# A change to a kernel

A Trainium2 kernel in raw Bass. Each change is traced through the code before it is run; then its result is given, and at the end why.

## The inputs

From the reference program:

~~~python
D_MODEL = 1024
BATCH = 1
SEQ = 256
DEPTH = 1
ATTN_HEAD_DIM = 64
ATTN_Q_HEADS = 16
ATTN_KV_HEADS = 2
ATTN_GROUP = ATTN_Q_HEADS // ATTN_KV_HEADS
ATTN_WIDTH = ATTN_Q_HEADS * ATTN_HEAD_DIM
ATTN_KV_WIDTH = ATTN_KV_HEADS * ATTN_HEAD_DIM
WINDOW = 128
ATTN_BLOCK = 128
HGRN_EXPAND = 128
HGRN_HEADS = D_MODEL // HGRN_EXPAND
HGRN_K = HGRN_EXPAND
HGRN_V = D_MODEL // HGRN_HEADS
HGRN_KEY_WIDTH = HGRN_HEADS * HGRN_K
HGRN_WIDTH = HGRN_HEADS * HGRN_V
CHUNK = 64
FFN_HIDDEN = -(-(8 * D_MODEL) // (3 * 256)) * 256
EPS = 1e-6
NEG_INF = -1e30
IN_SPLITS = (ATTN_WIDTH, ATTN_KV_WIDTH, ATTN_KV_WIDTH,
             HGRN_KEY_WIDTH, HGRN_KEY_WIDTH, HGRN_WIDTH, HGRN_WIDTH,
             D_MODEL, D_MODEL)
IN_WIDTH = sum(IN_SPLITS)
D_MIX = D_MODEL
SSD_WIDTH = D_MIX // 2
ATTN_WIDTH_2 = D_MIX - SSD_WIDTH
SSD_HEAD_DIM = 64
SSD_HEADS = SSD_WIDTH // SSD_HEAD_DIM
SSD_GROUPS = 2
SSD_HPG = SSD_HEADS // SSD_GROUPS
SSD_STATE = 128
SSD_CONV = 4
SSD_CHUNK = CHUNK
def setup_inputs(seed=0):
    out = dict(first_inputs(seed))
    for name, value in second_inputs(seed + 1).items():
        if name != "x":
            out[name + "_2"] = value
    return out
def setup_inputs(seed=0):
    import zlib
    import numpy as np
    out = dict(_drawn_inputs(seed))
    spreads = {}
    factors = {'b_in': 5.032,
     'attn_sinks': 8.0,
     'hgrn_lb_logits': 8.0,
     'hgrn_norm_g': 3.268,
     'norm_mix_w_2': 2.731,
     'ssd_conv_b_2': 8.0,
     'ssd_norm_w_2': 3.632,
     'norm_ffn_w_2': 3.052,
     'd_skip_2': 21.665}
    for name, (base, spread) in spreads.items():
        noise = np.random.default_rng([zlib.crc32(name.encode()), seed]).standard_normal(out[name].shape)
        drawn = base * np.exp(spread * noise) if base else spread * noise
        out[name] = __import__('jax').numpy.asarray(drawn.astype(out[name].dtype))
    for name, factor in factors.items():
        out[name] = (out[name] * factor).astype(out[name].dtype)
    return out
~~~

## The kernel

This version passes the check below. Parts that the changes do not touch are left out, as marked.

~~~python
from contextlib import ExitStack
import concourse.bass as bass
from concourse import mybir
F32 = mybir.dt.float32
F32R = mybir.dt.float32r
BF16 = mybir.dt.bfloat16
U32 = mybir.dt.uint32
ACT = mybir.ActivationFunctionType
ALU = mybir.AluOpType
AX_X = mybir.AxisListType.X
P = 128
D = 1024
KD = D // P
T = 256
TB = T // P
DH = 64
C = 64
FF = 2816
KF = FF // P
EPS = 1e-6
NEG = -1e30
NRAW, NHL = 4, 3
AHEAD = NHL - 1
KP = 4
W = 512
PAR = {}
NPAR = 0
for _name, _n in (("norm_mix_g", 8), ("b_in", 58), ("lb0", 8), ("lb1", 8), ("hgrn_norm_g", 8),
                  ("norm_ffn_g", 8), ("norm_final_g", 8), ("c", 8), ("norm_mix_w_2", 8), ("b_ada", 48),
                  ("conv_w", 32), ("conv_b", 8), ("d_skip", 4), ("ssd_norm_w", 4), ("norm_ffn_w_2", 8),
                  ("ffn_conv_w", 132), ("final_norm_w", 8), ("sinks", 16), ("dt_bias", 8), ("a_log", 8)):
    PAR[_name] = (NPAR, _n)
    NPAR += _n
def cm_tiles(n=4):
    return [("cm", m, m * P) for m in range(n)]
def tm_tiles(off, width):
    return [("tm", 2 + j, off, width, j) for j in range(TB)]
def group(weights, segments, tiles, evac, operand, kblocks=KD, kbase=0):
    parts = [(k, min(KP, kblocks - k)) for k in range(0, kblocks, KP)]
    return dict(w=weights, seg=segments, tiles=tiles, evac=evac, act=operand, parts=parts, kbase=kbase)
GROUPS = {}
for _i in range(2):
    for _name, _c in (("q", 0), ("hq", 1280), ("hf", 2304), ("hg", 4352), ("ga", 5376), ("gb", 6400)):
        GROUPS[f"{_name}{_i}"] = group("w_in", [(_c + _i * W, W)], cm_tiles(), "AAAA", "P1")
    GROUPS[f"hi{_i}"] = group("w_in", [(3328 + _i * W, W)], tm_tiles(0, W), "DD", "P1")
    GROUPS[f"ba{_i}"] = group("w_branch_attn", [(_i * W, W)], cm_tiles(), "DDDD", "PY")
    GROUPS[f"bh{_i}"] = group("w_branch_hgrn", [(_i * W, W)], cm_tiles(), "DDDD", "PY")
    GROUPS[f"out{_i}"] = group("w_out", [(_i * W, W)], cm_tiles(), "DDDD", "P1")
    GROUPS[f"down{_i}"] = group("w_ffn_down", [(_i * W, W)], cm_tiles(), "DDDD", "Z", KF)
    GROUPS[f"oo{_i}"] = group("w_out_2", [(_i * W, W)], cm_tiles(), "DDDD", "PY")
    GROUPS[f"dd{_i}"] = group("w_down_2", [(_i * W, W)], cm_tiles(), "DDDD", "Z", KF)
GROUPS["kv"] = group("w_in", [(1024, 256)], [("cm", 0, 0)] + tm_tiles(128, 128), "ADD", "P1")
NF = FF // 256
for _i in range(NF):
    GROUPS[f"f{_i}"] = group(("w_ffn_gate", "w_ffn_up"), [(_i * 256, 256), (_i * 256, 256)], cm_tiles(), "AADD", "P1")
    GROUPS[f"u{_i}"] = group("w_up_2", [(_i * 256, 256), (FF + _i * 256, 256)], cm_tiles(), "AAAA", "P1")
for _name, _c in (("z", 0), ("xs", 512), ("bc", 1024), ("q2", 1544), ("k2", 2056)):
    GROUPS[_name] = group("w_in_2", [(_c, W)], cm_tiles(), "AAAA", "P1")
GROUPS["v2"] = group("w_in_2", [(2568, W)], tm_tiles(0, W), "DD", "P1")
UNITS = [(1, 0, 0, 8, 1), (1, 0, 8, 8, 1), (1, 1, 0, 4, 2), (1, 1, 4, 4, 2), (1, 1, 8, 4, 2), (1, 1, 12, 4, 2),
         (2, 0, 0, 8, 1), (2, 1, 0, 4, 2), (2, 1, 4, 4, 2)]
NU1 = 6
WITH_ADA = [(_n, _i) for _n in ("q0", "q1") for _i in range(2)]
WITH_ADA += [(_n, 0) for _n in ("bh0", "bh1", "out0", "out1")] + [(f"f{_i}", 0) for _i in range(NF)]
WITH_ADA += [("down0", 0), ("down0", 2), ("down0", 4), ("down1", 0), ("down1", 2)]
class Signals:
    pass
def timeline():
    tl = [("load_x",), ("norm", 0), ("vectors",)]
    ada = iter(range(24))
    later = []
    def gemm(name, *after):
        parts = len(GROUPS[name]["parts"])
        for i in range(parts):
            tl.append(("panel", name, i))
            tl.extend(later)
            later.clear()
            if (name, i) in WITH_ADA:
                j = next(ada)
                tl.append(("ada", j))
                if j % 2:
                    later.append(("ada_sum", j // 2))
            if i == parts - 1:
                tl.append(("evac", name))
                if name.rstrip("0123456789") in ("f", "u", "xs", "bc"):
                    later.append(("tail", name))
            if i < len(after):
                tl.extend(after[i])
    def X(u):
        return [("pv", u - 1)] * (u > 0) + [("scores", u)] * (u < NU1)
    def Y(u):
        return [("pt", u)] * (u < NU1) + [("yT", u - 1)] * (u > 0)
    gemm("q0", [], [("setup",)])
    gemm("q1")
    gemm("kv", [], X(0))
    gemm("ga0", Y(0), X(1))
    gemm("ga1", Y(1), X(2))
    gemm("hq0", Y(2), X(3))
    gemm("hf0", Y(3), X(4))
    gemm("hi0", Y(4), X(5) + [("hprep", 0, 0)])
    gemm("hg0", Y(5) + [("hprep", 0, 1)], X(6) + [("hprep", 0, 2)])
    gemm("gb0", Y(6) + [("hprep", 0, 3)], [])
    gemm("gb1", [("hA", 0)], [("hB", 0)])
    gemm("hq1", [("hC", 0), ("hD", 0)])
    gemm("hf1", [], [("hprep", 1, 0)])
    gemm("hi1", [("hprep", 1, 1)], [("hprep", 1, 2)])
    gemm("hg1", [("hprep", 1, 3)])
    gemm("ba0", [("hA", 1)], [("hB", 1)])
    gemm("ba1", [("hC", 1)], [("hsplit", 0), ("hD", 1), ("hsplit", 1)])
    gemm("bh0")
    gemm("bh1", [("merge", 0)], [("merge", 1)])
    gemm("out0")
    gemm("out1", [], [("norm", 1)])
    for i in range(NF):
        gemm(f"f{i}")
    gemm("down0")
    gemm("down1", [], [], [], [("mod",)], [], [("norm", 2)])
    assert next(ada, None) is None, "every panel of w_ada has its place"
    gemm("xs", [("h_final",)])
    gemm("bc", [("dt",)])
    gemm("q2", [], [("xdt",), ("sA", 0)])
    gemm("k2", [("sY", 0), ("sA", 1)], [("sY", 1), ("scores", 6)])
    gemm("v2", [("pt", 6)], [("pv", 6), ("scores", 7)])
    gemm("z", [("pt", 7), ("yT", 6)], [("pv", 7), ("scores", 8), ("snorm",)])
    gemm("oo0", [("pt", 8), ("yT", 7), ("pv", 8), ("yT", 8)])
    gemm("oo1", [], [("norm", 3)])
    for i in range(NF):
        gemm(f"u{i}")
    gemm("dd0")
    gemm("dd1", [("gain",)], [("turn",)], [], [], [], [("norm", 4), ("store",)])
    return tl
def build(nc, IN, out):
    TL = timeline()
    panels = [(e[1], e[2]) for e in TL if e[0] == "panel"]
    PIDX = {p: i for i, p in enumerate(panels)}
    stream = [("w", q) for q in range(AHEAD)]
    for e in TL:
        if e[0] == "panel" and PIDX[e[1:]] + AHEAD < len(panels):
            stream.append(("w", PIDX[e[1:]] + AHEAD))
        elif e[0] == "ada":
            stream.append(("ada", e[1]))
    SIDX = {s: i for i, s in enumerate(stream)}
    slot_loads, landed = [0] * NRAW, []
    for i, (kind, q) in enumerate(stream):
        slot_loads[i % NRAW] += 16 * (len(GROUPS[panels[q][0]]["seg"]) if kind == "w" else 1)
        landed.append(slot_loads[i % NRAW])
    with ExitStack() as ctx:
        on = Signals()
        on.a_exp = ctx.enter_context(nc.semaphore("a_exp"))
        on.abc_psum = ctx.enter_context(nc.semaphore("abc_psum"))
        on.ada_done = ctx.enter_context(nc.semaphore("ada_done"))
        on.ada_psum = ctx.enter_context(nc.semaphore("ada_psum"))
        on.adt = ctx.enter_context(nc.semaphore("adt"))
        on.bcast = ctx.enter_context(nc.semaphore("bcast"))
        on.bm_psum = ctx.enter_context(nc.semaphore("bm_psum"))
        on.cb = ctx.enter_context(nc.semaphore("cb"))
        on.cb_psum = ctx.enter_context(nc.semaphore("cb_psum"))
        on.consts = ctx.enter_context(nc.semaphore("consts"))
        on.conv0 = ctx.enter_context(nc.semaphore("conv0"))
        on.conv_done = ctx.enter_context(nc.semaphore("conv_done"))
        on.dsink = ctx.enter_context(nc.semaphore("dsink"))
        on.dt_abs = ctx.enter_context(nc.semaphore("dt_abs"))
        on.dt_e = ctx.enter_context(nc.semaphore("dt_e"))
        on.dt_ln = ctx.enter_context(nc.semaphore("dt_ln"))
        on.dt_psum = ctx.enter_context(nc.semaphore("dt_psum"))
        on.dtw_hi = ctx.enter_context(nc.semaphore("dtw_hi"))
        on.dtw_lo = ctx.enter_context(nc.semaphore("dtw_lo"))
        on.dve_step = ctx.enter_context(nc.semaphore("dve_step"))
        on.esink = ctx.enter_context(nc.semaphore("esink"))
        on.evac_act = ctx.enter_context(nc.semaphore("evac_act"))
        on.evac_dve = ctx.enter_context(nc.semaphore("evac_dve"))
        on.ext_done = ctx.enter_context(nc.semaphore("ext_done"))
        on.ext_out = ctx.enter_context(nc.semaphore("ext_out"))
        on.g_done = ctx.enter_context(nc.semaphore("g_done"))
        on.hE1 = ctx.enter_context(nc.semaphore("hE1"))
        on.hE2 = ctx.enter_context(nc.semaphore("hE2"))
        on.hE3 = ctx.enter_context(nc.semaphore("hE3"))
        on.hE4 = ctx.enter_context(nc.semaphore("hE4"))
        on.hE5 = ctx.enter_context(nc.semaphore("hE5"))
        on.hKk = ctx.enter_context(nc.semaphore("hKk"))
        on.hKp = ctx.enter_context(nc.semaphore("hKp"))
        on.hQp = ctx.enter_context(nc.semaphore("hQp"))
        on.hQq = ctx.enter_context(nc.semaphore("hQq"))
        on.hS = ctx.enter_context(nc.semaphore("hS"))
        on.h_final = ctx.enter_context(nc.semaphore("h_final"))
        on.hat = ctx.enter_context(nc.semaphore("hat"))
        on.hat_psum = ctx.enter_context(nc.semaphore("hat_psum"))
        on.hb_done = ctx.enter_context(nc.semaphore("hb_done"))
        on.hdl = ctx.enter_context(nc.semaphore("hdl"))
        on.hdm = ctx.enter_context(nc.semaphore("hdm"))
        on.hf_log = ctx.enter_context(nc.semaphore("hf_log"))
        on.hfin = ctx.enter_context(nc.semaphore("hfin"))
        on.hk_done = ctx.enter_context(nc.semaphore("hk_done"))
        on.hkt = ctx.enter_context(nc.semaphore("hkt"))
        on.hkt_psum = ctx.enter_context(nc.semaphore("hkt_psum"))
        on.hkv_psum = ctx.enter_context(nc.semaphore("hkv_psum"))
        on.hq_done = ctx.enter_context(nc.semaphore("hq_done"))
        on.hs_done = ctx.enter_context(nc.semaphore("hs_done"))
        on.hsh = ctx.enter_context(nc.semaphore("hsh"))
        on.in_R2 = ctx.enter_context(nc.semaphore("in_R2"))
        on.in_brow = ctx.enter_context(nc.semaphore("in_brow"))
        on.in_dtw = ctx.enter_context(nc.semaphore("in_dtw"))
        on.in_par = ctx.enter_context(nc.semaphore("in_par"))
        on.in_rel = ctx.enter_context(nc.semaphore("in_rel"))
        on.in_x = [ctx.enter_context(nc.semaphore(f"in_x{b}")) for b in range(4)]
        on.k2_half = ctx.enter_context(nc.semaphore("k2_half"))
        on.kz = ctx.enter_context(nc.semaphore("kz"))
        on.kz_zero = ctx.enter_context(nc.semaphore("kz_zero"))
        on.lb_diff = ctx.enter_context(nc.semaphore("lb_diff"))
        on.lb_sig = ctx.enter_context(nc.semaphore("lb_sig"))
        on.c_silu = ctx.enter_context(nc.semaphore("c_silu"))
        on.merged = ctx.enter_context(nc.semaphore("merged"))
        on.mh = ctx.enter_context(nc.semaphore("mh"))
        on.mixed = ctx.enter_context(nc.semaphore("mixed"))
        on.negb = ctx.enter_context(nc.semaphore("negb"))
        on.negmax = ctx.enter_context(nc.semaphore("negmax"))
        on.o_bcast = ctx.enter_context(nc.semaphore("o_bcast"))
        on.o_copy = ctx.enter_context(nc.semaphore("o_copy"))
        on.o_psum = ctx.enter_context(nc.semaphore("o_psum"))
        on.o_rt = ctx.enter_context(nc.semaphore("o_rt"))
        on.o_rd = ctx.enter_context(nc.semaphore("o_rd"))
        on.o_sq = ctx.enter_context(nc.semaphore("o_sq"))
        on.oss_psum = ctx.enter_context(nc.semaphore("oss_psum"))
        on.ot_done = ctx.enter_context(nc.semaphore("ot_done"))
        on.ot_psum = ctx.enter_context(nc.semaphore("ot_psum"))
        on.out_left = ctx.enter_context(nc.semaphore("out_left"))
        on.out_right = ctx.enter_context(nc.semaphore("out_right"))
        on.panel_done = ctx.enter_context(nc.semaphore("panel_done"))
        on.pool_step = ctx.enter_context(nc.semaphore("pool_step"))
        on.probs = ctx.enter_context(nc.semaphore("probs"))
        on.probs_part = ctx.enter_context(nc.semaphore("probs_part"))
        on.pt_done = ctx.enter_context(nc.semaphore("pt_done"))
        on.pt_part = ctx.enter_context(nc.semaphore("pt_part"))
        on.pt_psum = ctx.enter_context(nc.semaphore("pt_psum"))
        on.pv_done = ctx.enter_context(nc.semaphore("pv_done"))
        on.pv_psum = ctx.enter_context(nc.semaphore("pv_psum"))
        on.act_fetch = ctx.enter_context(nc.semaphore("act_fetch"))
        on.hg_done = ctx.enter_context(nc.semaphore("hg_done"))
        on.sq2_done = ctx.enter_context(nc.semaphore("sq2_done"))
        on.ms2_done = ctx.enter_context(nc.semaphore("ms2_done"))
        on.rt2_done = ctx.enter_context(nc.semaphore("rt2_done"))
        on.rd2_done = ctx.enter_context(nc.semaphore("rd2_done"))
        on.rt_done = ctx.enter_context(nc.semaphore("rt_done"))
        on.rd_done = ctx.enter_context(nc.semaphore("rd_done"))
        on.scores_done = ctx.enter_context(nc.semaphore("scores_done"))
        on.seg = ctx.enter_context(nc.semaphore("seg"))
        on.seg_exp = ctx.enter_context(nc.semaphore("seg_exp"))
        on.sig_part = ctx.enter_context(nc.semaphore("sig_part"))
        on.snh = ctx.enter_context(nc.semaphore("snh"))
        on.snorm_done = ctx.enter_context(nc.semaphore("snorm_done"))
        on.sq_sum = ctx.enter_context(nc.semaphore("sq_sum"))
        on.sq2_sum = ctx.enter_context(nc.semaphore("sq2_sum"))
        on.sq_done = ctx.enter_context(nc.semaphore("sq_done"))
        on.ss_done = ctx.enter_context(nc.semaphore("ss_done"))
        on.stored = ctx.enter_context(nc.semaphore("stored"))
        on.sy = ctx.enter_context(nc.semaphore("sy"))
        on.sy_psum = ctx.enter_context(nc.semaphore("sy_psum"))
        on.tile_done = ctx.enter_context(nc.semaphore("tile_done"))
        on.tmp_done = ctx.enter_context(nc.semaphore("tmp_done"))
        on.u_ready = ctx.enter_context(nc.semaphore("u_ready"))
        on.u_silu = ctx.enter_context(nc.semaphore("u_silu"))
        on.uconv0 = ctx.enter_context(nc.semaphore("uconv0"))
        on.uconv_done = ctx.enter_context(nc.semaphore("uconv_done"))
        on.uh_done = ctx.enter_context(nc.semaphore("uh_done"))
        on.ur_zero = ctx.enter_context(nc.semaphore("ur_zero"))
        on.w_hi = ctx.enter_context(nc.semaphore("w_hi"))
        on.w_lo = ctx.enter_context(nc.semaphore("w_lo"))
        on.x_done = ctx.enter_context(nc.semaphore("x_done"))
        on.x_psum = ctx.enter_context(nc.semaphore("x_psum"))
        on.xc_done = ctx.enter_context(nc.semaphore("xc_done"))
        on.xd = ctx.enter_context(nc.semaphore("xd"))
        on.xd_psum = ctx.enter_context(nc.semaphore("xd_psum"))
        on.xr_zero = ctx.enter_context(nc.semaphore("xr_zero"))
        on.yT_done = ctx.enter_context(nc.semaphore("yT_done"))
        on.yT_psum = ctx.enter_context(nc.semaphore("yT_psum"))
        on.yTh = ctx.enter_context(nc.semaphore("yTh"))
        on.yrt = ctx.enter_context(nc.semaphore("yrt"))
        on.yrd = ctx.enter_context(nc.semaphore("yrd"))
        on.ybcast = ctx.enter_context(nc.semaphore("ybcast"))
        on.ysq = ctx.enter_context(nc.semaphore("ysq"))
        on.yss = ctx.enter_context(nc.semaphore("yss"))
        on.ytmp = ctx.enter_context(nc.semaphore("ytmp"))
        on.yz = ctx.enter_context(nc.semaphore("yz"))
        on.z_silu = ctx.enter_context(nc.semaphore("z_silu"))
        on.z_ready = ctx.enter_context(nc.semaphore("z_ready"))
        on.zh_done = ctx.enter_context(nc.semaphore("zh_done"))
        on.zt_done = ctx.enter_context(nc.semaphore("zt_done"))
        on.raw = [ctx.enter_context(nc.semaphore(f"raw{i}")) for i in range(NRAW)]
        TILE, USED, EV = {}, {}, {}
# ... lines 290 to 311 left out
        def sb(name, shape, dt=F32):
            return ctx.enter_context(nc.sbuf_tensor(name, shape, dt))
# ... lines 314 to 319 left out
        SCRK = 70
        arena = sb("arena", [P, (16 + SCRK) * 256])
        base = nc.sbuf_base - (16 + SCRK) * 1024
        def at(name, kb, shape, dt):
            return nc.alloc_sbuf_tensor_at(name, shape, dt, offset=base + kb * 1024)
# ... lines 325 to 328 left out
        def scr(kb, *dims):
            n = 1
            for d in dims:
                n *= d
            v = arena[:, int((16 + kb) * 256):int((16 + kb) * 256) + n]
            if len(dims) == 1:
                return v
            names = "abc"[:len(dims)]
            return v.rearrange(f"p ({' '.join(names)}) -> p {' '.join(names)}", **dict(zip(names[1:], dims[1:])))
# ... lines 338 to 341 left out
        PR, PT, YT = scr(12, 8, P), scr(16, 8, P), scr(20, 512)
        hQp, hKp, hAT, hKT, hS = scr(0, 4, T), scr(4, 4, T), scr(8, 8, P), scr(12, TB, 512), scr(16, 3, 512)
        GA, GB = scr(22, KD, T), scr(30, KD, T)
# ... lines 345 to 347 left out
        XC, XR = scr(0, 8, T), scr(8, 4, T + 3)
        SG, CB, XD = scr(22, 4, 384), scr(28, 384), scr(30, TB, 512)
        sY, sZ, sT = scr(34, 4, T), scr(38, 4, T), scr(42, 4, T)
        q2, k2z, v2, R2 = scr(46, 4, T), scr(50, 8, T), scr(58, TB, 512), scr(62, 8, T)
        TG, ZT = scr(60, 2, T), scr(62, 2, T)
        UR, UC = scr(30, 4, T + 2), scr(36, 4, T)
        OT, OUT = scr(28, KD, T), scr(8, TB, D)
# ... lines 355 to 360 left out
        UT = sb("UT", [P, P], BF16)
        reset = sb("reset", [P, T], BF16)
        R0, R1, R2a, oR0, oR1 = (sb(n, [P, w]) for n, w in (("R0", TB), ("R1", TB), ("R2a", TB), ("oR0", 8), ("oR1", 8)))
        XS, XSS = sb("XS", [P, TB, 4]), sb("XSS", [P, TB])
# ... lines 365 to 368 left out
        lb, oml, lbd = (sb(n, [P, 8]) for n in ("lb", "oml", "lbd"))
        cact, mod = sb("cact", [P, 8]), sb("mod", [P, 48])
        am, af = sb("am", [P, 8]), sb("af", [P, 8])
        RM, NM, DS, ES, SU, RD = (sb(n, [P, 2, 8]) for n in ("RM", "NM", "DS", "ES", "SU", "RD"))
        E5 = sb("E5", [P, 4, 4])
        dtH, dtL = sb("dtH", [P, KD, 8], F32R), sb("dtL", [P, KD, 8], F32R)
        DT, DR, DA, DE, ADT = (sb(n, [P, TB, 8]) for n in ("DT", "DR", "DA", "DE", "ADT"))
        nega, Bs = sb("nega", [P, 8]), sb("Bs", [P, 6, 8])
        ext_dram = nc.dram_tensor("ext_dram", (8, 384), F32).ap()
        ps = ctx.enter_context(nc.psum_tensor("ps", [P, 8, 512], F32))
# ... lines 379 to 386 left out
        def pc(name, i=0, n=1):
            return par[:, PAR[name][0] + i:PAR[name][0] + i + n]
        FIRST_USE = ("q0", "ba0", "bh0", "out0", "f0", "down0", "xs", "oo0", "u0", "dd0")
        OPND = {"P1": (p1H, p1L), "PY": (pyH, pyL), "Z": (zH, zL)}
        def operand_ready(name, k):
# ... lines 392 to 401 left out
            if name[:2] == "dd":
                return on.z_ready, NF + k // 2 + 1
            return on.u_ready, 8 * ("q0", "f0", "xs", "u0").index(name) + k + 1
        def h_ready(n, k):
            if n == 0:
                return on.x_done, k + 1
            return EV[f"{('out', 'down', 'oo', 'dd')[n - 1]}{k // 4}", k % 4]
# ... lines 409 to 447 left out
                sp.wait_ge(on.out_left, j + 1)
                sp.wait_ge(on.out_right, j + 1)
                sp.dma_start(out[0, j * P:(j + 1) * P, :], OUT[:, j, :]).then_inc(on.stored, 16)
            sp.wait_ge(on.stored, 16 * TB)
        @block.gpsimd
        def _(pool):
            steps = [0]
            def step(ins):
                steps[0] += 1
                ins.then_inc(on.pool_step, 1)
                pool.wait_ge(on.pool_step, steps[0])
            def select(t, cond, fill, op=ALU.is_ge):
                base_, mult, stp = cond
                step(pool.affine_select(out=t, in_=t, compare_op=op, fill=fill, base=base_,
                                        pattern=[[stp, t.shape[-1]]], channel_multiplier=mult))
            step(pool.memset(eps[:], EPS))
            step(pool.memset(nega[:], 0.0))
            step(pool.memset(ident[:], 0.0))
            select(ident[:], (0, 1, -1), 1.0, ALU.not_equal)
            step(pool.memset(ones[:], 1.0))
            step(pool.memset(identb[:], 0.0))
            select(identb[:], (0, 1, -1), 1.0, ALU.not_equal)
            step(pool.memset(mask1[:], 0.0))
            select(mask1[:, 0:P], (-1, -1, 1), NEG)
            select(mask1[:, P:2 * P], (0, 1, -1), NEG)
            step(pool.memset(mask2[:], 0.0))
            step(pool.memset(mask2[0:C, C:P], NEG))
            step(pool.memset(reset[:], 1.0))
            step(pool.memset(reset[:, 0:T:C], 0.0))
            step(pool.memset(J[:], 0.0))
            select(J[:], (-(P - 1), 1, 1), 1.0, ALU.not_equal)
            step(pool.memset(UT[:], 1.0))
            select(UT[:], (0, -1, 1), 0.0)
            step(pool.tensor_copy(CL[:], UT[:]))
            step(pool.memset(CL[0:C, C:P], 0.0))
            step(pool.memset(SL[:], 1.0))
            select(SL[:], (-1, 1, -1), 0.0)
            step(pool.memset(OL[:], 0.0))
            step(pool.memset(OL[0:C, :], 1.0))
            step(pool.memset(M0[:], 0.0))
            step(pool.tensor_scalar(M0[:, 0:C], CL[:, 0:C], -1.0, None, ALU.mult))
            step(pool.memset(M1[:], 0.0))
            step(pool.tensor_scalar(M1[:, C:P], CL[:, C:P], -1.0, None, ALU.mult))
            step(pool.tensor_copy(M1[0:C, 0:C], SL[0:C, 0:C]))
            step(pool.tensor_copy(hmask[0:C, :], UT[0:C, 0:C]))
            step(pool.tensor_copy(hmask[C:P, :], UT[C:P, C:P]))
            pool.memset(fetch2[:], 0.0).then_inc(on.consts, 1)
            for e in TL:
                if e[0] == "norm" and e[1]:
                    n = e[1]
                    for k in range(1, 6):
                        pool.wait_ge(on.sq_done, 8 * n + k + 1)
                        ins = pool.tensor_tensor(SQ[:, 0], SQ[:, 0], SQ[:, k], ALU.add)
                        if k < 5:
                            step(ins)
                        if n == 2:
                            pool.wait_ge(on.sq2_done, k + 1)
                            ins2 = pool.tensor_tensor(SQ2[:, 0], SQ2[:, 0], SQ2[:, k], ALU.add)
                            if k < 5:
                                step(ins2)
                    ins.then_inc(on.sq_sum, 1)
                    if n == 2:
                        ins2.then_inc(on.sq2_sum, 1)
        @block.scalar
        def _(act):
            def split_hi(q):
                i = SIDX["w", q]
                nk = GROUPS[panels[q][0]]["parts"][panels[q][1]][1]
                wd = sum(w for _, w in GROUPS[panels[q][0]]["seg"])
                act.wait_ge(on.raw[i % NRAW], landed[i])
                if q >= NHL:
                    act.wait_ge(*USED[q - NHL])
                nc.scalar.activation(wH[:, q % NHL, 0:nk, 0:wd], raw[:, i % NRAW, 0:nk, 0:wd], ACT.Copy).then_inc(on.w_hi, 1)
            def norm(n):
                nc.scalar.activation(fetch[:], eps[:], ACT.Sqrt).then_inc(on.act_fetch, 1)
                for k in range(KD if n else 0):
                    act.wait_ge(*h_ready(n, k))
                    nc.scalar.activation(SQ[:, k], hT[:, k], ACT.Square).then_inc(on.sq_done, 1)
                    if n == 2:
                        act.wait_ge(on.hg_done, k + 1)
                        nc.scalar.activation(SQ2[:, k], HG[:, k], ACT.Square).then_inc(on.sq2_done, 1)
                if n == 0:
                    for b in range(4):
                        act.wait_ge(on.in_x[b], 16)
                        for j in range(TB):
                            nc.scalar.activation(SQ[:, 2 * b + j], xtok[:, j, b * T:(b + 1) * T], ACT.Square,
                                                 accum_out=XS[:, j, b:b + 1]).then_inc(on.sq_done, 1)
                act.wait_ge(on.ss_done, n + 1)
                sums = XSS[:] if n == 0 else ssf if n == 4 else ss
                nc.scalar.activation(R0[:], sums, ACT.Sqrt, scale=1.0 / D, bias=eps[:, 0:1]).then_inc(on.rt_done, 1)
                if n == 2:
                    act.wait_ge(on.ms2_done, 1)
                    nc.scalar.activation(R2a[:], R2a[:], ACT.Sqrt, scale=1.0 / D, bias=eps[:, 0:1]).then_inc(on.rt2_done, 1)
                if n == 4:
                    return
                if n == 0:
                    split_hi(0)
                for k in range(KD):
                    act.wait_ge(on.tmp_done, 8 * n + k + 1)
                    if n < 2:
                        nc.scalar.activation(p1H[:, k], TMP[:, k], ACT.Copy).then_inc(on.uh_done, 1)
                    else:
                        o = (0 if n == 2 else 24) + k
                        nc.scalar.activation(p1H[:, k], TMP[:, k], ACT.Identity,
                                             bias=mod[:, o:o + 1]).then_inc(on.uh_done, 1)
                if n == 0:
                    split_hi(1)
            def evac(name):
                g = name.rstrip("0123456789")
                i = int(name[len(g):] or 0)
                def each(dst, f, **kw):
                    for m, t in enumerate(GROUPS[name]["tiles"]):
                        if GROUPS[name]["evac"][m] == "A":
                            act.wait_ge(on.tile_done, TILE[name, m])
                            bias = {a: b(m) if callable(b) else b for a, b in kw.items()}
                            nc.scalar.activation(dst(m), ps[:, t[1], 0:T], f, **bias).then_inc(on.evac_act, 1)
                if g == "q" and name in ("q0", "q1"):
                    each(lambda m: aQ[:, 4 * i + m], ACT.Identity, bias=lambda m: pc("b_in", 4 * i + m))
                elif name == "kv":
# ... lines 567 to 644 left out
            for e in TL:
# ... lines 646 to 653 left out
                if k == "panel":
                    q = PIDX[e[1:]] + AHEAD
                    if q < len(panels):
                        split_hi(q)
                elif k == "norm":
                    norm(e[1])
                elif k == "evac":
                    evac(e[1])
# ... lines 662 to 759 left out
        def _(dve):
            v = nc.vector
            steps = [0]
            def step(ins):
                steps[0] += 1
                ins.then_inc(on.dve_step, 1)
                dve.wait_ge(on.dve_step, steps[0])
            def tt(o, a, b, op):
                return v.tensor_tensor(o, a, b, op)
            def stt(o, a, s, b, op0, op1):
                return v.scalar_tensor_tensor(out=o, in0=a, scalar=s, in1=b, op0=op0, op1=op1)
            def split_lo(q):
                i = SIDX["w", q]
                nk = GROUPS[panels[q][0]]["parts"][panels[q][1]][1]
                wd = sum(w for _, w in GROUPS[panels[q][0]]["seg"])
                dve.wait_ge(on.w_hi, q + 1)
                tt(wL[:, q % NHL, 0:nk, 0:wd], raw[:, i % NRAW, 0:nk, 0:wd],
                       wH[:, q % NHL, 0:nk, 0:wd].bitcast(F32), ALU.subtract).then_inc(on.w_lo, 1)
            def norm(n):
                if n == 2:
                    for k in range(KD):
# ... lines 781 to 800 left out
                def low(k):
                    dve.wait_ge(on.uh_done, 8 * n + k + 1)
                    if n < 2:
                        tt(p1L[:, k], TMP[:, k], p1H[:, k].bitcast(F32), ALU.subtract).then_inc(on.u_ready, 1)
                    else:
                        o = (0 if n == 2 else 24) + k
                        stt(p1L[:, k], TMP[:, k], mod[:, o:o + 1], p1H[:, k].bitcast(F32), ALU.add,
                            ALU.subtract).then_inc(on.u_ready, 1)
                for k in range(KD):
# ... lines 810 to 818 left out
            def evac(name):
                g = name.rstrip("0123456789")
                i = int(name[len(g):] or 0)
                if name in ("q0", "q1", "q2"):
                    return
                if name == "kv":
# ... lines 825 to 865 left out
                elif g in ("oo", "dd"):
                    for m in range(4):
                        o = (16 if g == "oo" else 40) + 4 * i + m
                        dve.wait_ge(on.tile_done, TILE[name, m])
                        stt(hT[:, 4 * i + m], ps[:, m, 0:T], mod[:, o:o + 1], hT[:, 4 * i + m], ALU.mult, ALU.add).then_inc(on.evac_dve, 1)
                        if name == "dd1" and m:
                            gained(4 + m - 1)
# ... lines 873 to 915 left out
            def gained(k):
                dve.wait_ge(*h_ready(4, k))
                v.tensor_scalar(OT[:, k], hT[:, k], pc("final_norm_w", k), None, ALU.mult).then_inc(on.ot_done, 1)
            dve.wait_ge(on.in_par, 16)
            tt(lbd[:], pc("lb0", 0, 8), pc("lb1", 0, 8), ALU.subtract).then_inc(on.lb_diff, 1)
            for e in TL:
# ... lines 922 to 927 left out
                elif k == "panel":
                    q = PIDX[e[1:]] + AHEAD
                    if q < len(panels):
                        split_lo(q)
                elif k == "norm":
                    norm(e[1])
                elif k == "evac":
                    evac(e[1])
# ... lines 936 to 974 left out
                elif k == "ada_sum":
                    q = e[1]
                    dve.wait_ge(on.ada_psum, q + 1)
                    tt(mod[:, 4 * q:4 * q + 4], adaps, pc("b_ada", 4 * q, 4), ALU.add).then_inc(on.ada_done, 1)
                elif k == "mod":
                    dve.wait_ge(on.ada_done, 12)
                    step(stt(am[:], mod[:, 8:16], 1.0, pc("norm_mix_w_2", 0, 8), ALU.add, ALU.mult))
                    step(stt(af[:], mod[:, 32:40], 1.0, pc("norm_ffn_w_2", 0, 8), ALU.add, ALU.mult))
                elif k == "scores":
                    u = e[1]
# ... lines 985 to 1144 left out
                elif k == "snorm":
# ... lines 1146 to 1152 left out
                    def low(t):
                        dve.wait_ge(on.snh, t + 1)
                        tt(pyL[:, t], sY[:, t], pyH[:, t].bitcast(F32), ALU.subtract).then_inc(on.snorm_done, 1)
# ... lines 1156 to 1160 left out
                    low(3)
                if k == "norm" and e[1] == 2:
                    v.memset(XR[:, :, 0:3], 0.0).then_inc(on.xr_zero, 1)
                if k == "norm" and e[1] == 3:
                    v.memset(UR[:, :, 0:2], 0.0).then_inc(on.ur_zero, 1)
        @block.tensor
        def _(pe):
            mm = nc.tensor.matmul
            def tr(o, i):
                return nc.tensor.transpose(o, i, ident[:])
            def spread(o, column):
                return mm(o, column.broadcast_to([P, P]), ident[:], start=True, stop=True)
            def turn(k):
                pe.wait_ge(on.ot_done, k + 1)
                for j in range(TB):
                    last = tr(ps[:, 4 + 2 * j + k // 4, (k % 4) * P:(k % 4 + 1) * P], OT[:, k, j * P:(j + 1) * P])
                    if k == KD - 1:
                        last.then_inc(on.ot_psum, 1)
            ada_sums = [0]
            def panel(name, part):
                q = PIDX[name, part]
# ... lines 1182 to 1187 left out
                def product(t, k):
                    for x, (wt, at_) in enumerate(((wH, aH), (wH, aL), (wL, aH))):
                        st = part == 0 and k == 0 and x == 0
                        en = final and k == nk - 1 and x == 2
                        if t[0] == "cm":
                            last = mm(ps[:, t[1], 0:T], wt[:, slot, k, t[2]:t[2] + P], at_[:, k0 + k, :],
                                      start=st, stop=en)
                        else:
                            last = mm(ps[:, t[1], 0:t[3]], at_[:, k0 + k, t[4] * P:(t[4] + 1) * P],
                                      wt[:, slot, k, t[2]:t[2] + t[3]], start=st, stop=en)
                    return last
                if part == 0 and name in FIRST_USE:
                    for m, t in enumerate(g["tiles"]):
                        if (name, m) in BANKFREE:
                            pe.wait_ge(*BANKFREE[name, m])
                    for k in range(nk):
                        pe.wait_ge(*operand_ready(name, k))
                        for t in g["tiles"]:
                            last = product(t, k)
                else:
                    for m, t in enumerate(g["tiles"]):
                        if part == 0 and (name, m) in BANKFREE:
                            pe.wait_ge(*BANKFREE[name, m])
                        for k in range(nk):
                            if m == 0 and name in FIRST_USE:
                                pe.wait_ge(*operand_ready(name, k0 + k))
                            last = product(t, k)
                        if final:
                            last.then_inc(on.tile_done, 1)
                if not final:
                    last.then_inc(on.panel_done, 1)
            pe.wait_ge(on.pool_step, 5)
            for e in TL:
                k = e[0]
                if k == "load_x":
                    for b in range(4):
                        pe.wait_ge(on.in_x[b], 16)
                        for kk in range(2):
                            for j in range(TB):
                                last = tr(ps[:, 4 + b, kk * T + j * P:kk * T + (j + 1) * P],
                                          xtok[:, j, (2 * b + kk) * P:(2 * b + kk + 1) * P])
                        last.then_inc(on.x_psum, 1)
                elif k == "panel":
                    panel(e[1], e[2])
                elif k == "norm":
                    n = e[1]
                    pe.wait_ge(on.ada_done, ada_sums[0])
                    if n == 0:
                        pe.wait_ge(on.x_done, KD)
                    if n == 4:
                        for kk in range(4, KD - 1):
                            turn(kk)
                        pe.wait_ge(*EV["dd1", 1])
                    sums = ssf if n == 4 else ss
                    for kk in (0, 6, 7) if n else ():
                        if kk:
                            pe.wait_ge(on.sq_done, 8 * n + kk + 1)
                        else:
                            pe.wait_ge(on.sq_sum, n)
                        for j in range(TB):
                            last = mm(sums[:, j:j + 1], SQ[:, kk, j * P:(j + 1) * P], ones[:, 0:1], start=kk == 0,
                                      stop=kk == KD - 1)
                        if n == 2:
                            if kk:
                                pe.wait_ge(on.sq2_done, kk + 1)
                            else:
                                pe.wait_ge(on.sq2_sum, 1)
                            for j in range(TB):
                                last = mm(ss2[:, j:j + 1], SQ2[:, kk, j * P:(j + 1) * P], ones[:, 0:1], start=kk == 0,
                                          stop=kk == KD - 1)
                    if n:
                        last.then_inc(on.ss_done, 1)
                    if n == 4:
                        turn(KD - 1)
                        continue
                    if n == 2:
                        pe.wait_ge(on.rd2_done, 1)
                        for j in range(TB):
                            spread(rb[:, j * P:(j + 1) * P], R2a[:, j:j + 1])
                        for j in range(TB):
                            last = spread(rb2[:, j * P:(j + 1) * P], R1[:, j:j + 1])
                    else:
                        pe.wait_ge(on.rd_done, n + 1)
                        for j in range(TB):
                            last = spread(rb[:, j * P:(j + 1) * P], R1[:, j:j + 1])
                    last.then_inc(on.bcast, 1)
                elif k == "ada_sum":
                    q = e[1]
                    pe.wait_ge(on.w_lo, SIDX["ada", 2 * q + 1] + 1)
                    pe.wait_ge(on.ada_done, q)
                    if q == 0:
                        pe.wait_ge(on.x_done, KD)
                    elif q == 2:
                        pe.wait_ge(on.o_sq, 4)
                    elif q == 7:
                        pe.wait_ge(on.tmp_done, 16)
                    for t in range(4):
                        last = mm(adaps[:, t:t + 1], acc[:, t * P:(t + 1) * P], ones[:, 0:1], start=True, stop=True)
                    last.then_inc(on.ada_psum, 1)
                    ada_sums[0] += 1
                elif k == "scores":
                    u = e[1]
                    kind, n, h0, nh, nk = UNITS[u]
                    if u:
                        pe.wait_ge(on.probs, u)
                    if u > 1:
                        pe.wait_ge(on.yT_done, u - 1)
                    if kind == 1:
                        pe.wait_ge(on.consts, 1)
                        pe.wait_ge(*EV["q1", 3])
                        pe.wait_ge(on.kz, 4)
                        pe.wait_ge(on.ada_done, 2)
                    else:
                        pe.wait_ge(*EV["q2", 3])
                        pe.wait_ge(*EV["k2", 3])
                        pe.wait_ge(on.in_R2, 16)
                        pe.wait_ge(on.seg, 2)
                    for hh in range(nh):
                        h = h0 + hh
                        o = sc45[:, hh * nk * P:(hh + 1) * nk * P]
                        ks = slice(0, nk * P) if n else slice(0, P)
                        if kind == 1:
                            mm(o, identb[:], mask1[:, (2 - nk) * P:2 * P], start=True, stop=False)
                            last = mm(o, aQ[:, h // 2, n * P:(n + 1) * P], aKZ[:, 2 * (h // 8) + h % 2, ks],
                                      start=False, stop=True)
                        else:
                            mm(o, J[:], R2[:, h, (2 - nk) * P:2 * P], start=True, stop=False)
                            mm(o[:, (nk - 1) * P:nk * P], identb[:], mask2[:], start=False, stop=False)
                            last = mm(o, q2[:, h // 2, n * P:(n + 1) * P], k2z[:, h, ks], start=False, stop=True)
                    last.then_inc(on.scores_done, 1)
                elif k == "pt":
                    u = e[1]
                    pe.wait_ge(on.probs, u + 1)
                    if u:
                        pe.wait_ge(on.pv_done, u)
                        pe.wait_ge(on.pt_done, u)
                    if u == NU1:
                        pe.wait_ge(on.sy, 4)
                        pe.wait_ge(on.cb, 2)
                    if u == len(UNITS) - 1:
                        pe.wait_ge(on.ytmp, 4)
                    for b in range(8):
                        last = tr(pt67[:, b * P:(b + 1) * P], PR[:, b, :])
                    last.then_inc(on.pt_psum, 1)
                elif k == "pv":
                    u = e[1]
                    kind, n, h0, nh, nk = UNITS[u]
                    pe.wait_ge(on.pt_done, u + 1)
                    if kind == 1:
                        pe.wait_ge(*EV["kv", 2])
                    else:
                        pe.wait_ge(*EV["v2", 1])
                    for hh in range(nh):
                        h = h0 + hh
                        for kb in range(nk):
                            vv = aV[:, kb, (h // 8) * DH:(h // 8 + 1) * DH] if kind == 1 else v2[:, kb, h * DH:(h + 1) * DH]
                            last = mm(ps[:, 6, hh * DH:(hh + 1) * DH], PT[:, hh * nk + kb, :], vv, start=kb == 0,
                                      stop=kb == nk - 1)
                    last.then_inc(on.pv_psum, 1)
                elif k == "yT":
                    u = e[1]
                    kind, n, h0, nh, nk = UNITS[u]
# ... lines 1350 to 1484 left out
INPUTS = ["x", "w_in", "b_in", "w_branch_attn", "w_branch_hgrn", "w_out", "w_ffn_gate", "w_ffn_up", "w_ffn_down",
          "w_ada_2", "w_in_2", "w_out_2", "w_up_2", "w_down_2"]
def kernel(**inputs):
# ... lines 1488 to 1490 left out
    def cols(a):
        return np.asarray(a).reshape(-1, P).T
    def rows(a):
        return np.broadcast_to(np.asarray(a).reshape(1, -1), (P, np.asarray(a).size))
# ... lines 1495 to 1507 left out
    for name, a in given.items():
        arrays["in_" + name] = a
        IN[name] = nc.dram_tensor("in_" + name, a.shape, mybir.dt.from_np(a.dtype), kind="ExternalInput").ap()
    out = nc.dram_tensor("out", (1, T, D), F32, kind="ExternalOutput").ap()
# ... lines 1512 to 1514 left out
~~~

## The check

Each version is built for the chip and then run in the instruction-level simulator with its race detector on. The run must end, and the outputs must be finite and agree with the reference within bounds. A version can fail by a data race, a semaphore race, a deadlock, NaN or inf, wrong values, a read of memory that it has not written, or a refusal by the build. The simulator fills memory that was never written with NaN and refuses most reads of bytes that still belong to an earlier tile.

## Change 1, to the kernel above

~~~diff
--- before.py
+++ after.py
@@ -60,9 +60,9 @@
 UNITS = [(1, 0, 0, 8, 1), (1, 0, 8, 8, 1), (1, 1, 0, 4, 2), (1, 1, 4, 4, 2), (1, 1, 8, 4, 2), (1, 1, 12, 4, 2),
          (2, 0, 0, 8, 1), (2, 1, 0, 4, 2), (2, 1, 4, 4, 2)]
 NU1 = 6
-WITH_ADA = [(_n, _i) for _n in ("q0", "q1") for _i in range(2)]
+WITH_ADA = [(_n, 1) for _n in ("q0", "q1")]
 WITH_ADA += [(_n, 0) for _n in ("bh0", "bh1", "out0", "out1")] + [(f"f{_i}", 0) for _i in range(NF)]
-WITH_ADA += [("down0", 0), ("down0", 2), ("down0", 4), ("down1", 0), ("down1", 2)]
+WITH_ADA += [("down0", 0), ("down0", 1), ("down0", 3), ("down0", 4), ("down1", 0), ("down1", 2), ("down1", 3)]
 class Signals:
     pass
 def timeline():
@@ -114,7 +114,7 @@
     for i in range(NF):
         gemm(f"f{i}")
     gemm("down0")
-    gemm("down1", [], [], [], [("mod",)], [], [("norm", 2)])
+    gemm("down1", [], [], [], [], [("mod",)], [("norm", 2)])
     assert next(ada, None) is None, "every panel of w_ada has its place"
     gemm("xs", [("h_final",)])
     gemm("bc", [("dt",)])
@@ -495,15 +495,15 @@
             for e in TL:
                 if e[0] == "norm" and e[1]:
                     n = e[1]
-                    for k in range(1, 6):
+                    for k in range(1, 4):
                         pool.wait_ge(on.sq_done, 8 * n + k + 1)
                         ins = pool.tensor_tensor(SQ[:, 0], SQ[:, 0], SQ[:, k], ALU.add)
-                        if k < 5:
+                        if k < 3:
                             step(ins)
                         if n == 2:
                             pool.wait_ge(on.sq2_done, k + 1)
                             ins2 = pool.tensor_tensor(SQ2[:, 0], SQ2[:, 0], SQ2[:, k], ALU.add)
-                            if k < 5:
+                            if k < 3:
                                 step(ins2)
                     ins.then_inc(on.sq_sum, 1)
                     if n == 2:
@@ -1239,7 +1239,7 @@
                             turn(kk)
                         pe.wait_ge(*EV["dd1", 1])
                     sums = ssf if n == 4 else ss
-                    for kk in (0, 6, 7) if n else ():
+                    for kk in (0, 4, 5, 6, 7) if n else ():
                         if kk:
                             pe.wait_ge(on.sq_done, 8 * n + kk + 1)
                         else:
~~~

### Trace

1. Hunks, in diff order.
 - `WITH_ADA`, first line: q0 and q1 now each carry one `ada` event, at part 1, instead of two each.
 - `WITH_ADA`, third line: down0 parts 0, 1, 3, 4 and down1 parts 0, 2, 3 replace down0 0, 2, 4 and down1 0, 2. Both lines move `("ada", j)` and `("ada_sum", q)` in the timeline, and so touch the `raw` slots, `w_lo`, `ada_psum`, `ada_done`, `adaps` and `acc`.
 - `gemm("down1", ...)`: `("mod",)` moves from after part 3 to after part 4.
 - GpSimd loop: `range(1, 6)` becomes `range(1, 4)`, and the two `step` guards become `k < 3`. Touches SQ, SQ2, `pool_step`, `sq_sum`, `sq2_sum`.
 - TensorE sums: kk runs over (0, 4, 5, 6, 7) instead of (0, 6, 7). Touches `ss`, `ss2`, `ssf`, SQ[4], SQ[5], SQ2[4], SQ2[5].

2. Count of `ada` events. NF = 2816 // 256 = 11. Before: 4 + 4 + 11 + 5 = 24. After: 2 + 4 + 11 + 7 = 24. `ada = iter(range(24))` is therefore exhausted exactly, and `assert next(ada, None) is None` holds. down0 and down1 have kblocks 22, hence parts at 0, 4, 8, 12, 16, 20: six parts, so indices 3 and 4 exist. q0 and q1 have two parts, so index 1 exists.

3. New placement of `ada`, by hand. j=0 at q0 part 1; j=1 at q1 part 1; j=2 bh0; j=3 bh1; j=4 out0; j=5 out1; j=6..16 at f0..f10; j=17 down0 part 0; 18 part 1; 19 part 3; 20 part 4; 21 down1 part 0; 22 part 2; 23 part 3. An odd j appends `("ada_sum", j // 2)` to `later`, and `later` is flushed right after the next `panel` event. So ada_sum 0 lands after panel kv part 0; ada_sum 1 after panel bh1 part 1; ada_sum 2 after out1 part 1; ada_sum 7 (j=15, f9) after f10 part 0 or f9's next part, namely f9 part 1; ada_sum 11 after down1 part 4.

4. Is `mod` still behind the last sum? At down1 part 4 the order is panel, ada_sum 11, then after[4] = mod. `dve.wait_ge(on.ada_done, 12)` on VectorE then follows VectorE's own ada_sum 11 in its queue. That move is consistent with the new placement.

5. Stream order of the weight panels. `stream` is rebuilt from TL: w0, w1, w2 (at q0 part 0), w3, ada0 (q0 part 1), w4 (q1 part 0), w5, ada1 (q1 part 1), w6 (kv part 0). `landed` and SIDX follow from it. SIDX["ada", 1] = 7, so ada_sum 0 on TensorE waits `w_lo` >= 8, which covers w0..w5 plus two ada entries. Each `split_lo` increments `w_lo` once; the ada branch that does the same is in lines left out, but its place in the order has moved together with SIDX. The first sum also waits `on.ada_done, 0` and `on.x_done, KD`, both reachable by then.

6. Which waits quote an `ada_done` count as a constant? In the TensorE code `scores` has, for kind 1:
 `pe.wait_ge(on.ada_done, 2)`.
 The others are `pe.wait_ge(on.ada_done, q)` and `pe.wait_ge(on.ada_done, ada_sums[0])`, which scale with the placement, and the 12 of step 4. The constant 2 needs ada_sum 0 and ada_sum 1 both done. The question is where ada_sum 1 stands relative to the first kind-1 scores.

7. Position of scores 0. `gemm("kv", [], X(0))`; X(0) = [] + [("scores", 0)], since `("pv", u-1)` is multiplied by u > 0 and 0 < NU1. kv has two parts, so the TensorE events run: panel kv 0, ada_sum 0, panel kv 1, scores 0 (the evac entry of kv precedes it). UNITS[0] is (1, 0, 0, 8, 1), kind 1, so the wait is taken.

8. The same point before the change, as a check. j=0, 1 on q0 and j=2, 3 on q1 gave ada_sum 0 after panel q1 part 0 and ada_sum 1 after panel kv part 0. Both preceded scores 0, so `ada_done` could reach 2. The constant matched that schedule and the diff leaves it as it was.

9. After the change, who can raise `ada_done` to 2? The printed increment is on VectorE: `tt(mod[:, 4 * q:4 * q + 4], adaps, ...).then_inc(on.ada_done, 1)`, one per ada_sum event, after `dve.wait_ge(on.ada_psum, q + 1)`. `ada_psum` is incremented by `last.then_inc(on.ada_psum, 1)` in TensorE's own ada_sum branch. Could an unseen line add another increment? The waits `on.ada_done, q` before sum q and 12 before `mod` need exactly one per sum in all twelve, so an additional increment would make those counts meaningless. The count at scores 0 is 1.

10. Following it. TensorE's sequencer stands at `ada_done >= 2` before scores 0. The matmuls that would make ada_sum 1 come later in the same TensorE instruction stream, after panel bh1 part 1. VectorE at its own ada_sum 1 would wait `ada_psum >= 2`, with the count at 1. VectorE and ScalarE may run ahead for some events, but they soon need `scores_done` or `tile_done` from TensorE; in any case neither produces `ada_psum`. The cycle is scores 0 (TensorE) → `ada_done` 2 → VectorE ada_sum 1 → `ada_psum` 2 → TensorE ada_sum 1, behind scores 0. No timing can break it.

11. Remaining places: GpSimd and TensorE sums. The fold now adds SQ[1..3] into SQ[0]; k=1, 2 go through `step`, k=3 carries `sq_sum`. TensorE takes kk=0 (start) and 4, 5, 6, 7 (stop at 7). The slices 0..3, 4, 5, 6, 7 are each counted once. For kk=4, `pe.wait_ge(on.sq_done, 8n+5)` follows ScalarE's Square of slice 4, and the n==2 arm waits `sq2_done` 5. All eight slices stay covered.

12. Is SQ[4] or SQ[5] overwritten too early by the next norm, now that TensorE reads them? ScalarE itself waits `on.ss_done, n + 1` inside norm(n), which follows TensorE's last sum matmul, before it can reach the next norm's Squares. The read is closed. Start only on kk=0 per column is the form used before. For j=0 and j=1 in one bank, kk=0 of column 1 clears the bank's bits as in the earlier version; by the Trainium skill's PSUM page the next non-first matmul then overwrites where a bit is clear, which would matter for column 0 at kk=4. That page also gives any `first_mm` the whole bank, on the quadrants the matmul writes, as its zero region. The earlier code had the same start pattern with kk=6 in that role, so this hunk neither adds nor removes it; whether it loses a sum on the simulator is not settled here. It lies at norm 1, far behind step 10.

13. The other fixed waits, `q == 2` on `o_sq` 4 and `q == 7` on `tmp_done` 16, guard sums that now come later than before, so their conditions are already produced earlier in the timeline.

14. Weighing. The hunks for the square sums hold as a re-split. The `WITH_ADA` thinning at q0 and q1 leaves only one sum ahead of scores 0, while that branch demands two. This is certain on every schedule and is met near the start, at the kv panel, before norm 1 and everything later. The forecast is that TensorE stops for ever at scores 0 and the rest of the engines run dry behind it.

Verdict before the run: it deadlocks (chance of passing: 2 in 100).

### Result

The version deadlocked.

~~~text
DeadlockException: Deadlock detected!
simulate(): machine quiescent with 45 timeline(s) still parked — deadlock:
  core 0 I-1911: parked on SemWait { wait: SyncWait { sync_type: semaphore, id: 199, ant_name: Some("scores_done"), wait_mode: sem_ge_imm, wait_value: Some(1), wait_reg: None }, receive_overhead_ns: 7 }
  core 0 I-3867: parked on SemWait { wait: SyncWait { sync_type: semaphore, id: 102, ant_name: Some("ada_done"), wait_mode: sem_ge_imm, wait_value: Some(2), wait_reg: None }, receive_overhead_ns: 29 }
[cut]
~~~

## Trying a fix

Steps 6 to 10 found this fault. `scores_done` 1 and `ada_done` 2 are the parked waits shown; the rest is cut. The count becomes `ada_sums[0]`, the sums already issued. Sum 1 now stands where sum 2 stood, so its `o_sq` guard moves along.

~~~diff
--- before.py
+++ after.py
@@ -1278,5 +1278,5 @@
                     if q == 0:
                         pe.wait_ge(on.x_done, KD)
-                    elif q == 2:
+                    elif q == 1:
                         pe.wait_ge(on.o_sq, 4)
                     elif q == 7:
@@ -1297,5 +1297,5 @@
                         pe.wait_ge(*EV["q1", 3])
                         pe.wait_ge(on.kz, 4)
-                        pe.wait_ge(on.ada_done, 2)
+                        pe.wait_ge(on.ada_done, ada_sums[0])
                     else:
                         pe.wait_ge(*EV["q2", 3])
~~~

Scores 0 now waits for `ada_done` 1, which the sum after kv part 0 supplies, so TensorE goes on. The `o_sq` wait stays after bh1 part 1, the place where it could be met before, and now precedes sum 1. What remains is a fixed count in a left-out line, or a fault in the re-split square sums that the deadlock hid. The start pattern of those sums is the one that passed earlier, so a pass is likely. Chance of passing: 84 in 100.

The patched version passed the check.

The pass confirms that TensorE gets past scores 0 and that all twelve sums complete; the patched version was not run on a chip. The patch cures the fault: scores still waits for every sum issued before it, and no part of the change is given up. Moving the `o_sq` guard to `q == 1` was not tested alone, so its need is not proven. The printed lines show no other place to mend; the left-out lines cannot be checked here.

## Why change 1 failed

The deciding rule comes from the code: an engine must not wait for a count that needs its own later instruction. Before the change, `ada` events 0 to 3 sat on the four parts of q0 and q1, so sums 0 and 1 both stood ahead of scores 0 and the constant was met. The semaphores and queues are real, so a chip would hang too, though that was not run.

The trace in hindsight. The forecast before the run was right, by the real cause; steps 6 to 10 decided it.

Step 13 is incomplete. "guard sums that now come later than before" holds for sums 2 and 7. Sum 1 now takes the place after bh1 part 1 where sum 2 waited `o_sq` 4, and has no such wait. The patched version restores it with `elif q == 1:`. Whether its absence would race was not run; the bank layout is left out.

Step 12's doubt assumed "For j=0 and j=1 in one bank"; the layout of `ss` is left out. The patched version keeps that start pattern and passed in a simulator that follows the written-bits of PSUM, so no sum was lost there; whether the two columns share a bank cannot be read from the printed lines, and no chip run was made. Step 5 rested partly on a left-out branch.

To carry over. When events are moved in a schedule shared by all engines, recount at each fixed semaphore value how many increments precede it, and check that waits keyed to an event's index still guard the same place in the timeline.
